# Transformer layer with differential and neighbourhood attention and a gated FFN

A Trainium2 kernel in Tile, and a series of changes to it. Each change is traced through the code, then its result is given.

The kernel computes a layer over 256 tokens: layer norm, two kinds of attention heads, an output projection, a gated feed-forward part and a last layer norm. Weights stream in by DMA as raw slab tiles, ScalarE and VectorE split them into high and low float32r parts, and TensorE sums three matmuls per product in PSUM. In the later feed-forward groups, unit pairs run as seven or eight block products, and some operands are sums or differences made ahead of time. A Python loop walks `order`, and before each step it emits loads, parts of coming pairs that a clock model finds ready (`next_part`), side tasks and the parts that `finish_parts` must supply. Slab tiles share 46 slots, other temporaries share small rings such as `s` with 4 buffers, and `taken` and `left_over` track which slab tiles still have readers to come.

## The inputs

The reference program's inputs, by name, type and shape:

~~~text
x: float32 [1, 256, 2048]
ln_in_g: float32 [2048]
ln_in_b: float32 [2048]
w_in: float32 [1, 2048, 6144]
na_rpb: float32 [1, 8, 15, 31]
lambda_q1: float32 [1, 128]
lambda_k1: float32 [1, 128]
lambda_q2: float32 [1, 128]
lambda_k2: float32 [1, 128]
diff_subln_g: float32 [1, 256]
rel_bias_table: float32 [32, 4]
w_out: float32 [1, 2048, 2048]
ln1_g: float32 [1, 2048]
ln1_b: float32 [1, 2048]
w_gate: float32 [1, 2048, 5632]
w_up: float32 [1, 2048, 5632]
w_down: float32 [1, 5632, 2048]
ln2_g: float32 [1, 2048]
ln2_b: float32 [1, 2048]
~~~

## The kernel

This version passes the check below. Parts that the changes do not touch are left out, as marked.

~~~python
from contextlib import ExitStack
import numpy as np
import concourse.bass as bass
import concourse.tile as tile
from concourse import mybir
from concourse._compat import with_exitstack
F32 = mybir.dt.float32
F32R = mybir.dt.float32r
AF = mybir.ActivationFunctionType
ALU = mybir.AluOpType
AX = mybir.AxisListType
P = 128
S = 256
D = 2048
KT = D // P
DFF = 5632
NFC = DFF // 512
KF = DFF // P
NA_H = 8
DF_H = 4
GW = 64
ALPHA = 2.0 ** 0.25
EPS = 1e-5
LAM_INIT = 0.8 - 0.6 * 1.0
QSCALE = 128.0 ** -0.5
MASKED = -1e30
ALL = slice(None)
SLACK = 1.6
BACKLOG = 3.0
SPARE = 2
URGENT = 3
NSG = 5
SLOTS = 46
SEVEN = (0, 2, 4, 6)
SEVEN_D = (range(0, 22, 2), range(0, 18, 2))
class Engine:
    def __init__(self, timed, engine, name):
        self.timed, self.engine, self.name = timed, engine, name
    def __getattr__(self, op):
# ... lines 40 to 50 left out
class Timed:
    LATENCY = dict(pe=0.2, act=0.15, dve=0.13, pool=0.1, dma=1.2)
    def __init__(self, nc):
        self.nc = nc
        self.clock = dict(pe=0.0, act=0.0, dve=0.0, pool=0.0, dma=0.7)
        self.cells = {}
        self.tensor = Engine(self, nc.tensor, "pe")
        self.scalar = Engine(self, nc.scalar, "act")
        self.vector = Engine(self, nc.vector, "dve")
        self.gpsimd = Engine(self, nc.gpsimd, "pool")
        self.sync = Engine(self, nc.sync, "sp")
    def __getattr__(self, name):
        return getattr(self.nc, name)
    def times(self, ap):
        name, dims = ap.tensor.name, list(ap.ap)
        if name not in self.cells:
            self.cells[name] = (np.zeros(64), np.zeros(64))
        at = np.array([ap.offset % dims[0][0] if dims[0][0] > 0 else 0])
        for step, num in dims[1:]:
            at = np.add.outer(at, np.arange(num) * step).ravel()
        return (*self.cells[name], np.unique(at // 64 % 64))
    def ready(self, *aps):
        return max([float(w[c].max()) for w, _, c in map(self.times, aps)], default=0.0)
    def idle(self, *aps):
        return max([float(max(w.max(), r.max())) for w, r, _ in map(self.times, aps)], default=0.0)
# ... lines 76 to 115 left out
    def follows(self, tile, last):
        self.times(tile)[1][:] = self.idle(last)
class Banks:
    def __init__(self, nc, pool, nm):
        self.nc, self.pool, self.nm = nc, pool, nm
        self.count, self.left, self.passing = 0, [], []
    def settle(self):
        self.left += self.passing
        self.passing = []
    def take(self):
        self.settle()
        t = self.pool.tile([P, 512], F32, tag="acc", name=self.nm("acc"))
        if self.count < 8:
            self.count += 1
        else:
            old = min(self.left, key=lambda b: self.nc.idle(b))
            self.left.remove(old)
            self.nc.follows(t, old)
        return t
    def side(self):
        t = self.take()
        self.passing.append(t)
        return t
    def give(self, t):
        self.left.append(t)
    def next_idle(self):
        if self.count < 8:
            return 0.0
        return min([self.nc.idle(b) for b in self.left + self.passing], default=1e9)
class Side:
    def __init__(self, nc, banks):
        self.nc, self.banks = nc, banks
        self.tasks = []
    def add(self, gen, first=False):
        task = [None, gen]
        self.tasks.insert(0 if first else len(self.tasks), task)
    def advance(self, task):
        try:
            task[0] = next(task[1])
        except StopIteration:
            self.tasks.remove(task)
    def look(self):
        for task in list(self.tasks):
            if task[0] is None:
                self.advance(task)
    def at(self, task):
        engine, aps = task[0]
        when = self.nc.ready(*aps)
        return max(when, self.banks.next_idle()) if engine == "pe" else when
# ... lines 165 to 199 left out
def layer_kernel(ctx: ExitStack, tc: tile.TileContext, A: dict, out: bass.AP):
    nc = Timed(tc.nc)
    ctx.enter_context(tc.manual_schedule())
    const = ctx.enter_context(tc.tile_pool(name="const", bufs=1))
    small = ctx.enter_context(tc.tile_pool(name="small", bufs=4))
    tmp = ctx.enter_context(tc.tile_pool(name="tmp", bufs=2))
    slab = ctx.enter_context(tc.tile_pool(name="slab", bufs=SLOTS))
    dram = ctx.enter_context(tc.tile_pool(name="dram", bufs=1, space=bass.MemoryType.DRAM))
    ps = ctx.enter_context(tc.tile_pool(name="ps", bufs=8, space=bass.MemoryType.PSUM))
    uid = [0]
    def nm(s):
        uid[0] += 1
        return f"{s}_{uid[0]}"
    taken, left_over = [], []
    def slot(shape, dt=F32):
        t = slab.tile(shape, dt, tag="slab", name=nm("sl"))
        if len(taken) + len(left_over) >= SLOTS and left_over:
            old = min(left_over, key=lambda x: nc.idle(x))
            left_over.remove(old)
            nc.follows(t, old)
        taken.append(t)
        return t
    def room():
        return SLOTS - len(taken)
    def leave(*tiles):
        for t in tiles:
            taken.remove(t)
            left_over.append(t)
    uses = {}
    def used(key, n, *tiles):
        uses[key] = uses.get(key, 0) + 1
        if uses[key] == n:
            leave(*tiles)
    rings = {}
    def ring(tag, bufs, shape=(P, 2, S), dt=F32):
        tiles = rings.setdefault(tag, [])
        tiles.append(tmp.tile(list(shape), dt, tag=tag, name=nm(tag), bufs=bufs))
        if len(tiles) > bufs:
            nc.follows(tiles[-1], tiles[-1 - bufs])
        return tiles[-1]
# ... lines 240 to 242 left out
    def chunk(ts, c):
        return ts[c // 2][:, (c % 2) * 512 : (c % 2) * 512 + 512]
    def load_x(t):
        for c in range(4):
            nc.sync.dma_start(chunk(h[t], c), A["x"][0, t * P : (t + 1) * P, c * 512 : (c + 1) * 512])
    def bcast_vec(ap):
        ts = [slot([P, 1024]) for _ in range(2)]
        for i in range(2):
            nc.gpsimd.dma_start(ts[i], ap[:, i * 1024 : (i + 1) * 1024].to_broadcast([P, 1024]))
        return ts
    units = []
    def add_group(name, ks, srcs, lhs, seven=None):
        for i, k in enumerate(ks):
            un = dict(group=name, k=k, first=i == 0, last=i == len(ks) - 1, srcs=srcs, lhs=lhs)
            un["pairs"] = seven is not None
            un["seven"] = un["pairs"] and k // 2 in seven
            units.append(un)
    W_IN = A["w_in"][0]
    W_OUT = A["w_out"][0]
    W_G = A["w_gate"][0]
    W_U = A["w_up"][0]
    W_D = A["w_down"][0]
# ... lines 265 to 269 left out
    def add_f(c):
        add_group(("f", c), range(KT), [W_G[:, c * 512 : (c + 1) * 512], W_U[:, c * 512 : (c + 1) * 512]], h1T)
# ... lines 272 to 279 left out
    U = len(units)
    raw, wh, wl = {}, {}, {}
    h_d = dram.tile([2 * P, D], F32, name="h_d")
    mid_d = dram.tile([NFC * P, 1024], F32, name="mid_d")
    def load(u):
        if u >= U:
            return
        un = units[u]
        if un["group"] == ("d", 0) and un["k"] == 24:
            for t in range(2):
                h[t] = [slot([P, 1024]) for _ in range(2)]
                for i in range(2):
                    nc.sync.dma_start(h[t][i], h_d[t * P : (t + 1) * P, i * 1024 : (i + 1) * 1024])
        if un["group"] == ("d", 0) and un["k"] % 4 == 0:
            c = un["k"] // 4
            side.drain_until(lambda: have.get(("mid whole", c), 0) == 2)
            mid_whole[c] = slot([P, 2, 4, P])
            nc.sync.dma_start(mid_whole[c], mid_d[c * P : (c + 1) * P, :])
        elif un["group"] == ("d", 1) and un["seven"] and un["k"] % 2 == 0:
            i = un["k"] // 2
            mid_pair[i] = slot([P, 2, 2, P])
            nc.sync.dma_start(
                mid_pair[i],
                mid_d[i // 2 * P : (i // 2 + 1) * P, :].rearrange("p (a b) -> p a b", b=512)[
                    :, :, i % 2 * 256 : (i % 2 + 1) * 256
                ],
            )
        r = slot([P, 1024])
        raw[u] = r
        k, srcs = units[u]["k"], units[u]["srcs"]
        w = 1024 // len(srcs)
        for i, src in enumerate(srcs):
            nc.sync.dma_start(r[:, i * w : (i + 1) * w], src[k * P : (k + 1) * P, :])
    def split_hi(u):
        wh[u] = slot([P, 1024], F32R)
        nc.scalar.activation(wh[u], raw[u], AF.Copy)
    def split_lo(u):
        wl[u] = slot([P, 1024], F32R)
        nc.vector.tensor_tensor(wl[u], raw[u], wh[u].bitcast(F32), op=ALU.subtract)
    acc = {}
    def tokens(x, t):
        return x[:, t] if len(x.shape) == 3 else x[:, t * P : (t + 1) * P]
    def mm_step(t, u):
# ... lines 323 to 328 left out
        st, sp = un["first"], un["last"]
        hi, lo = wh[u], wl[u]
        nc.tensor.matmul(a0, xh, hi[:, :512], start=st, stop=False)
        nc.tensor.matmul(a1, xh, hi[:, 512:], start=st, stop=False)
        nc.tensor.matmul(a0, xh, lo[:, :512], start=False, stop=False)
        nc.tensor.matmul(a1, xh, lo[:, 512:], start=False, stop=False)
        nc.tensor.matmul(a0, xl, hi[:, :512], start=False, stop=sp)
        nc.tensor.matmul(a1, xl, hi[:, 512:], start=False, stop=sp)
        if t == 1:
            leave(hi, lo)
            g, k = un["group"], un["k"]
            if k % 4 == 3:
                if g == "nv":
                    leave(*hT_tiles[k // 4])
                elif g == ("o", 1):
                    leave(*mixT_tiles[k // 4])
    def mm_step32(t, u, lhs):
        un = units[u]
        if un["first"]:
            acc[t] = [acc_bank() for _ in range(2)]
        for i, a in enumerate(acc[t]):
            nc.tensor.matmul(
                a, lhs[un["k"]], raw[u][:, i * 512 : (i + 1) * 512], start=un["first"], stop=un["last"]
            )
    FFN = 8 * KT
    SG = FFN + KT
    SE = SG + 2 * NSG * KT
    WARM = 14
    NF0 = 8
    NF1 = 8
    L1 = 5
    L2 = 8
    R0 = 3
    R1 = 8
    AHEAD = 7
    AHEAD_S = 38
    AHEAD_N = 16
    NPRE = 7
    NPRE_S = 11
    KEPT = 8
    stats, mv, rstd = {}, {}, {}
    def ln_chunk(key, c, src):
        if key not in stats:
            stats[key] = small.tile([P, 4, 6], F32, tag="stats", name=nm("stats"))
        nc.vector.bn_stats(stats[key][:, c, :], src)
    def rsqrt(dst, src, mul, post=None):
        nc.gpsimd.tensor_scalar(dst, src, mul, EPS, op0=ALU.mult, op1=ALU.add)
        w = dst.shape[1]
        nc.gpsimd.tensor_tensor(dst, dst, mhalf if w == 1 else mhalf.to_broadcast([P, w]), op=ALU.pow)
        if post is not None:
            nc.gpsimd.tensor_scalar(dst, dst, post, 0.0, op0=ALU.mult, op1=ALU.add)
    def ln_end(key):
        mv[key] = small.tile([P, 2], F32, tag="mv", name=nm("mv"))
        nc.vector.bn_aggr(mv[key], stats[key])
        rstd[key] = small.tile([P, 1], F32, tag="rstd", name=nm("rstd"))
        rsqrt(rstd[key], mv[key][:, 1:2], 1.0)
    def ln_scale(key, y, g):
        nc.vector.scalar_tensor_tensor(y, y, mv[key][:, 0:1], g, op0=ALU.subtract, op1=ALU.mult)
    def ln_shift(key, y, b):
        nc.vector.scalar_tensor_tensor(y, y, rstd[key], b, op0=ALU.mult, op1=ALU.add)
    def new_T(store, tiles, j):
        hi = slot([P, 4, S], F32R)
        lo = slot([P, 4, S], F32R)
        tiles[j] = (hi, lo)
        for i in range(4):
            store[4 * j + i] = (hi[:, i, :], lo[:, i, :])
    def pe_transpose4(nat):
        bk = bank()
        for i in range(4):
            nc.tensor.transpose(out=bk[:, i * P : (i + 1) * P], in_=nat[:, i * P : (i + 1) * P], identity=ident)
        return bk
    side = Side(nc, banks)
    have = {}
    hT_tiles, h1T_tiles, mid_tiles, mixT_tiles = {}, {}, {}, {}
    def evac_T(bk, hi, lo, t):
        bv = bk.rearrange("p (a b) -> p a b", b=P)
        hs, ls = hi[:, :, t * P : (t + 1) * P], lo[:, :, t * P : (t + 1) * P]
        nc.scalar.activation(hs, bv, AF.Copy)
        nc.vector.tensor_tensor(ls, bv, hs.bitcast(F32), op=ALU.subtract)
    whole = {"in": {}, "1": {}}
    def ln_side(key, t, g, b, store, tiles, n_whole):
        def apply():
            for c in range(4):
                ln_scale((key, t), chunk(h[t], c), chunk(g, c))
                ln_shift((key, t), chunk(h[t], c), chunk(b, c))
                have[key, t, c, "norm"] = 1
                yield "dve", []
        side.add(apply(), first=True)
        for c in range(4):
            while (key, t, c, "norm") not in have:
                yield None
            if t == 1 and c % 2:
                leave(g[c // 2], b[c // 2])
            yield "pe", [chunk(h[t], c)]
            if c not in tiles:
                new_T(store, tiles, c)
            bk = pe_transpose4(chunk(h[t], c))
            if key == "1":
                nc.gpsimd.dma_start(h_d[t * P : (t + 1) * P, c * 512 : (c + 1) * 512], chunk(h[t], c))
                if c % 2:
                    leave(h[t][c // 2])
                if c not in hF:
                    hF[c] = slot([P, 4, S])
                f = hF[c][:, :, t * P : (t + 1) * P]
                nc.scalar.copy(f, bk.rearrange("p (a b) -> p a b", b=P))
                have["hF", c] = have.get(("hF", c), 0) + 1
                if t == 0 and 4 * c < n_whole:
                    for i in range(4):
                        whole[key][4 * c + i] = f[:, i, :]
                    have[key, "whole", c] = 1
                side.add(part_split(key, t, c, f, tiles[c], t == 0 and 4 * c < n_whole))
                if t == 1:
                    for i in range(2):
                        side.add(more_forms(2 * c + i))
            elif t == 0 and 4 * c < n_whole:
                f = ring("nb", 2, (P, 4, P))
                nc.scalar.copy(f, bk.rearrange("p (a b) -> p a b", b=P))
                for i in range(4):
                    whole[key][4 * c + i] = f[:, i, :]
                have[key, "whole", c] = 1
                side.add(whole_split(key, c, f, tiles[c]))
            else:
                evac_T(bk, *tiles[c], t)
                have[key, t, c] = 1
    def whole_split(key, c, f, parts):
        return part_split(key, 0, c, f, parts, True)
    def part_split(key, t, c, f, parts, late):
        hi, lo = (x[:, :, t * P : (t + 1) * P] for x in parts)
        while late and (key, 1, 3) not in have:
            yield None
        yield "act", [f]
        nc.scalar.activation(hi, f, AF.Copy)
        yield "dve", [hi]
        nc.vector.tensor_tensor(lo, f, hi.bitcast(F32), op=ALU.subtract)
        have[key, t, c] = 1
        if key == "1":
            used(("hF", c), 4, hF[c])
    hF, forms, halves, form_slots = {}, {}, [], []
    def more_forms(i):
        c, k = i // 2, 2 * (i % 2)
        while have.get(("hF", c), 0) < 2:
            yield None
        yield "dve", [hF[c]]
        ab, cd = hF[c][:, k : k + 2, :P], hF[c][:, k : k + 2, P:]
        if i in SEVEN:
            n = 4
            f = ring("s", 4, (P, 4, P))
            nc.vector.tensor_tensor(f[:, 0], cd[:, 0], ab[:, 0], op=ALU.subtract)
            nc.vector.tensor_tensor(f[:, 3], cd[:, 0], cd[:, 1], op=ALU.subtract)
            nc.vector.tensor_tensor(f[:, 1], cd[:, 1], f[:, 0], op=ALU.subtract)
            nc.vector.tensor_tensor(f[:, 2], ab[:, 1], f[:, 1], op=ALU.subtract)
        else:
            n = 2
            f = ring("s", 4, (P, 4, P))
            nc.vector.tensor_tensor(f[:, :2], ab, cd, op=ALU.subtract)
        used(("hF", c), 4, hF[c])
        f = f[:, :n]
        if n == 4:
            parts = slot([P, 2, n, P], F32R)
            form_slots.append(parts)
        elif len(halves) % 2 == 0:
            halves.append(slot([P, 2, 2, 2, P], F32R))
            form_slots.append(halves[-1])
            parts = halves[-1][:, 0]
        else:
            parts = halves[-1][:, 1]
            halves.append(None)
        yield "act", [f]
        nc.scalar.activation(parts[:, 0], f, AF.Copy)
        yield "dve", [parts]
        nc.vector.tensor_tensor(parts[:, 1], f, parts[:, 0].bitcast(F32), op=ALU.subtract)
        forms[i] = [(parts[:, 0, m, :], parts[:, 1, m, :]) for m in range(n)]
        have["forms", i] = 1
    warm = ring("s", 4, (P, 512), mybir.dt.bfloat16)
    nc.vector.memset(warm, 0.0)
    tiny = const.tile([P, 1], F32, name="tiny")
    nc.scalar.activation(tiny, warm[:, :1], AF.Identity)
    gbrow = ring("nb", 2, (P, 512))
    nc.gpsimd.memset(gbrow, 0.0)
    for i, n in enumerate(("ln_in_g", "ln_in_b")):
        nc.scalar.dma_start(gbrow[i * 4 : (i + 1) * 4, :], A[n].rearrange("o (c n) -> (o c) n", n=512))
    ident = const.tile([P, P], F32, name="ident")
# ... lines 511 to 517 left out
    mhalf = const.tile([P, 1], F32, name="mhalf")
    nc.gpsimd.memset(mhalf, -0.5)
    bk = bank()
    for i in range(WARM):
        nc.tensor.matmul(bk, warm[:, :P], warm, start=True, stop=True)
    nc.clock["pe"] *= 2
    gbh = ring("o", 2, (P, 512), F32R)
    gbl = ring("o", 2, (P, 512), F32R)
    nc.scalar.activation(gbh, gbrow, AF.Copy)
    pick = const.tile([P, 8], F32R, name="pick")
# ... lines 528 to 531 left out
    def spread(i):
        rows[i] = acc_bank()
        p = pick[:, i : i + 1].to_broadcast([P, P])
        nc.tensor.matmul(rows[i], p, gbh, start=True, stop=False)
        nc.tensor.matmul(rows[i], p, gbl, start=False, stop=True)
    def spread_end(i):
        nc.scalar.copy(chunk(g_in if i < 4 else b_in, i % 4), rows[i])
        banks.give(rows.pop(i))
# ... lines 540 to 555 left out
    def ln_in_second():
        for i in range(4):
            yield "dve", [chunk(h[1], i)]
            ln_chunk(("in", 1), i, chunk(h[1], i))
        ln_end(("in", 1))
        yield "dve", [mv["in", 1]]
        yield from ln_side("in", 1, g_in, b_in, hT, hT_tiles, NF0)
        side.add(setup())
    side.add(ln_in_second())
    cap = const.tile([P, S], F32, name="cap")
    rel = const.tile([32, DF_H], F32, name="rel")
    subg = const.tile([P, 2], F32, name="subg")
    nlam = const.tile([P, 1], F32, name="nlam")
    t5 = []
    def setup():
# ... lines 571 to 582 left out
        diag = small.tile([DF_H, 512], F32, tag="diag", name="diag", bufs=1)
        nc.vector.tensor_copy(diag, bk[:DF_H, :])
        leave(onehot)
        diag_d = dram.tile([DF_H, 512], F32, name="diag_d")
# ... lines 587 to 594 left out
        lp = small.tile([P, 2, P], F32, tag="lp", name="lp", bufs=1)
        nc.vector.tensor_tensor(lp, lv[:, 0:4:2, :], lv[:, 1:4:2, :], op=ALU.mult)
        leave(lv)
        ls = const.tile([P, 2], F32, name="ls")
# ... lines 599 to 607 left out
    def split_out(dst, src):
        hi, lo = dst
        nc.scalar.activation(hi, src, AF.Copy)
        nc.vector.tensor_tensor(lo, src, hi.bitcast(F32), op=ALU.subtract)
    def mm3(out, x, y, start=True, stop=True):
        (xh, xl), (yh, yl) = x, y
        nc.tensor.matmul(out, xh, yh, start=start, stop=False)
        nc.tensor.matmul(out, xh, yl, start=False, stop=False)
        nc.tensor.matmul(out, xl, yh, start=False, stop=stop)
    def cut(parts, *index):
        return tuple(x[index] for x in parts)
# ... lines 619 to 629 left out
    def heads(name, hm):
        return cut(qk[name, hm // 4], ALL, hm % 4, ALL)
    def softmax(s, bk, bias, sums):
        mx = small.tile([P, 2], F32, tag="mx", name=nm("mx"), bufs=8)
# ... lines 634 to 662 left out
    def take(what, n):
        while free[what] < n:
            yield None
        free[what] -= n
    def diff_head(hd):
# ... lines 668 to 671 left out
        for qt in range(2):
# ... lines 673 to 681 left out
            r = small.tile([P, 2], F32, tag="sums", name=nm("sums"), bufs=8)
# ... lines 683 to 709 left out
        ms = small.tile([P, 2], F32, tag="ms", name=nm("ms"))
        for qt in range(2):
            nc.scalar.activation(o[:, qt, :], bk[:, qt * S : (qt + 1) * S], AF.Square, accum_out=ms[:, qt : qt + 1])
        rs = small.tile([P, 2], F32, tag="rs", name=nm("rs"))
# ... lines 714 to 751 left out
    def na_head(hd):
# ... lines 753 to 756 left out
        yield from take("s", 1)
        s = ring("s", 4)
        for qt in range(2):
            nc.vector.tensor_tensor(
# ... lines 761 to 765 left out
        free["nb"] += 1
        while have.get("nq", 0) < 4 or have.get("nk", 0) < 4:
            yield None
        yield "pe", [*heads("nq", hd), *heads("nk", hd)]
# ... lines 770 to 776 left out
        r = small.tile([P, 2], F32, tag="sums", name=nm("sums"), bufs=8)
# ... lines 778 to 783 left out
        free["s"] += 1
        while have.get("nv", 0) < 2:
            yield None
        yield "pe", [*pt[0], *pt[1], *vt["nv", 0], *vt["nv", 1]]
# ... lines 788 to 807 left out
    def mid_side(c, t, m):
        yield "pe", [m]
        bk = pe_transpose4(m)
        f = ring("nb", 2, (P, 512))
        nc.scalar.copy(f, bk)
        nc.gpsimd.dma_start(mid_d[c * P : (c + 1) * P, t * 512 : (t + 1) * 512], f)
        have["mid whole", c] = have.get(("mid whole", c), 0) + 1
    def mid_hi(c):
        hi, lo = mid_tiles[c] = slot([P, 2, 4, P], F32R), slot([P, 2, 4, P], F32R)
        nc.scalar.activation(hi, mid_whole[c], AF.Copy)
    def mid_lo(c):
        hi, lo = mid_tiles[c]
        nc.vector.tensor_tensor(lo, mid_whole[c], hi.bitcast(F32), op=ALU.subtract)
        used(("mid", c), 2 if any(i // 2 == c for i in SEVEN_D[0]) else 1, mid_whole[c])
        for i in range(4):
            mid[4 * c + i] = hi[:, :, i, :], lo[:, :, i, :]
        have["mid", c, 0] = have["mid", c, 1] = 1
    sums = {}
    def op(engine, fn, reads=(), after=(), early=False, takes=0):
        return dict(engine=engine, fn=fn, reads=reads, after=after, early=early, takes=takes, done=False)
    def one_parts(u):
        def lo():
            split_lo(u)
            leave(raw[u])
        return [
            op("act", lambda: split_hi(u), lambda: [raw[u]], takes=1),
            op("dve", lo, lambda: [wh[u]], (0,), takes=1),
        ]
    def seven_parts(u):
        r1, r2 = raw[u], raw[u + 1]
        s = sums[u] = {}
        def t1():
            s["t"] = slot([P, 2, 512])
            nc.vector.tensor_tensor(s["t"][:, 0], r1[:, :512], r1[:, 512:], op=ALU.add)
        def t3():
            nc.vector.tensor_tensor(s["t"][:, 1], r1[:, 512:], r2[:, 512:], op=ALU.add)
        def hi11():
            s["b11"] = slot([P, 2, 512], F32R)
            nc.scalar.activation(s["b11"][:, 0], r1[:, :512], AF.Copy)
        def lo11():
            nc.vector.tensor_tensor(s["b11"][:, 1], r1[:, :512], s["b11"][:, 0].bitcast(F32), op=ALU.subtract)
            leave(r1)
        def hi13():
            s["hi"], s["lo"] = slot([P, 2, 512], F32R), slot([P, 2, 512], F32R)
            nc.scalar.activation(s["hi"], s["t"], AF.Copy)
        def lo13():
            nc.vector.tensor_tensor(s["lo"], s["t"], s["hi"].bitcast(F32), op=ALU.subtract)
        def add(col):
            def to_t():
                nc.gpsimd.dma_start(s["t"][:, 0], r2[:, col * 512 : col * 512 + 512], accum_op=ALU.add)
            return to_t
        def hi(n):
            def f():
                s[n] = slot([P, 2, 512], F32R)
                nc.scalar.activation(s[n][:, 0], s["t"][:, 0], AF.Copy)
            return f
        def lo(n):
            def f():
                nc.vector.tensor_tensor(s[n][:, 1], s["t"][:, 0], s[n][:, 0].bitcast(F32), op=ALU.subtract)
                if n == 4:
                    leave(s["t"], r2)
            return f
        return [
            op("dve", t1, lambda: [r1], (), True, 1),
            op("dve", t3, lambda: [r1, r2], (0,), True),
            op("act", hi13, lambda: [s["t"]], (0, 1), True, 2),
            op("dve", lo13, lambda: [s["hi"]], (2,), True),
            op("pool", add(1), lambda: [s["lo"]], (3,), True),
            op("act", hi(2), lambda: [s["t"][:, 0]], (4,), True, 1),
            op("dve", lo(2), lambda: [s[2][:, 0]], (5,), True),
            op("pool", add(0), lambda: [s[2][:, 1]], (6,), True),
            op("act", hi(4), lambda: [s["t"][:, 0]], (7,), True, 1),
            op("dve", lo(4), lambda: [s[4][:, 0]], (8,), True),
            op("act", hi11, lambda: [r1], takes=1),
            op("dve", lo11, lambda: [s["b11"][:, 0]], (10,)),
            op("act", lambda: split_hi(u + 1), lambda: [r2], takes=1),
            op("dve", lambda: split_lo(u + 1), lambda: [wh[u + 1]], (12,), takes=1),
        ]
    NEEDS = [(10, 11), (12, 13), (12, 13), range(4), range(4), range(7), range(10)]
    form_tiles = {}
    def add_mid_parts(u, parts):
        i = units[u]["k"] // 2
        c, first = i // 2, units[u]["group"][1] == 0
        x = mid_whole[c][:, :, i % 2 * 2 : i % 2 * 2 + 2] if first else mid_pair[i]
        n = len(parts)
        if first and c not in mid_tiles:
            parts += [
                op("act", lambda: mid_hi(c), lambda: [x], (), True, 2),
                op("dve", lambda: mid_lo(c), lambda: [mid_tiles[c][0]], (n,), True),
            ]
            n += 2
        def total():
            f = parts[n]["f"] = slot([P, 4, P])
            nc.vector.tensor_tensor(f[:, 0], x[:, 1, 0], x[:, 0, 0], op=ALU.subtract)
            nc.vector.tensor_tensor(f[:, 3], x[:, 1, 0], x[:, 1, 1], op=ALU.subtract)
            nc.vector.tensor_tensor(f[:, 1], x[:, 1, 1], f[:, 0], op=ALU.subtract)
            nc.vector.tensor_tensor(f[:, 2], x[:, 0, 1], f[:, 1], op=ALU.subtract)
            if first:
                used(("mid", c), 2, mid_whole[c])
            else:
                leave(mid_pair[i])
        def hi():
            form_tiles[u] = slot([P, 2, 4, P], F32R)
            nc.scalar.activation(form_tiles[u][:, 0], parts[n]["f"], AF.Copy)
        def lo():
            g = form_tiles[u]
            nc.vector.tensor_tensor(g[:, 1], parts[n]["f"], g[:, 0].bitcast(F32), op=ALU.subtract)
            leave(parts[n]["f"])
            forms[u] = [(g[:, 0, m, :], g[:, 1, m, :]) for m in range(4)]
            have["forms", u] = 1
        parts += [
            op("dve", total, lambda: [x], (), True, 1),
            op("act", hi, lambda: [parts[n]["f"]], (n,), True, 1),
            op("dve", lo, lambda: [form_tiles[u][:, 0]], (n + 1,), True),
        ]
    def w_block(u, row, col):
        cols = slice(col * 512, col * 512 + 512)
        return wh[u + row][:, cols], wl[u + row][:, cols]
    def is_down(u):
        return units[u]["group"][0] == "d" and isinstance(units[u]["group"], tuple)
    def products(u):
        k = units[u]["k"]
        i = k // 2
        def x(row, t):
            return lambda: tuple(tokens(p, t) for p in units[u]["lhs"][k + row])
        def f(m):
            return lambda: forms[u if is_down(u) else i][m]
        def b(row, col):
            return lambda: w_block(u, row, col)
        def t13(m):
            return lambda: (sums[u]["hi"][:, m], sums[u]["lo"][:, m])
        def t24(n):
            return lambda: (sums[u][n][:, 0], sums[u][n][:, 1])
        a_, b_, c_, d_ = x(0, 0), x(1, 0), x(0, 1), x(1, 1)
        if units[u]["seven"]:
            def b11():
                return sums[u]["b11"][:, 0], sums[u]["b11"][:, 1]
# ... lines 945 to 973 left out
        ]
    q, part, gate = {}, {}, {}
    def take_product(u, n):
        m, x, w = products(u)[n]
        name = units[u]["group"]
        start, left, over = order_of[u, n]
        if start:
            q[m] = acc_bank()
        stop = m not in left
        (xh, xl), (yh, yl) = x(), w()
        nc.tensor.matmul(q[m], xh, yh, start=start, stop=False)
        nc.tensor.matmul(q[m], xh, yl, start=False, stop=False)
        nc.tensor.matmul(q[m], xl, yh, start=False, stop=stop)
        if over:
            k = units[u]["k"]
            s = sums.get(u)
            leave(*([wh[u], wl[u]] if s is None else [s["b11"], s["hi"], s["lo"], s[2], s[4]]), wh[u + 1], wl[u + 1])
            if u == SE - 2:
                leave(*[x for c in range(4) for x in h1T_tiles[c]], *form_slots)
            if is_down(u):
                if u in form_tiles:
                    leave(form_tiles[u])
                if name[1] == 1 and k % 4 == 2:
                    leave(*mid_tiles[k // 4])
        if is_down(u):
            down_ends(name[1], left, m)
        else:
            ffn_ends(name, left, m)
    def ffn_ends(name, left, m):
        stop = m not in left
        if not any(x in left for x in (1, 6, 7)) and 1 in q:
# ... lines 1005 to 1008 left out
            nc.vector.tensor_tensor(vw[:, 0], q[7], e[:, 1], op=ALU.add)
            part["tiles"] = e, vw
            part["q1"], part["v"], part["vw"], part["w"] = e[:, 0], e[:, 1], vw[:, 0], vw[:, 1]
            for x in (1, 6, 7):
                banks.give(q.pop(x))
        if stop and m == 2:
            block_end(name, 0, 0, q[2], part["q1"], ALU.add)
            banks.give(q.pop(2))
        elif stop and m == 3:
            nc.vector.tensor_tensor(part["w"], q[3], part["v"], op=ALU.add)
            banks.give(q.pop(3))
        elif stop and m == 5:
            block_end(name, 0, 1, q[5], part["w"], ALU.add)
            block_end(name, 1, 1, q[5], part["vw"], ALU.add)
            banks.give(q.pop(5))
        elif stop and m == 4:
            block_end(name, 1, 0, q[4], part["vw"], ALU.subtract)
            leave(*part["tiles"])
            banks.give(q.pop(4))
    def down_ends(n, left, m):
        def y(t, half):
            return chunk(h[t], 2 * n + half)
        def into(t, half, a, op, last=False):
            nc.vector.tensor_tensor(y(t, half), y(t, half), a, op=op)
            if last:
                ln_chunk(("2", t), 2 * n + half, y(t, half))
        def scaled_into(t, half, a, op):
            nc.vector.scalar_tensor_tensor(y(t, half), y(t, half), ALPHA, a, op0=ALU.mult, op1=op)
        if not any(x in left for x in (1, 5, 6, 7)) and 1 in q:
            e = slot([P, 2, 512])
            nc.scalar.copy(e[:, 0], q[1])
            nc.vector.tensor_tensor(e[:, 1], q[6], e[:, 0], op=ALU.subtract)
            scaled_into(0, 0, q[1], ALU.add)
            for t, half, op in ((0, 1, ALU.add), (1, 1, ALU.add), (1, 0, ALU.subtract)):
                scaled_into(t, half, e[:, 1], op)
            leave(e)
            into(0, 1, q[5], ALU.add)
            into(1, 1, q[5], ALU.add)
            into(1, 1, q[7], ALU.add)
            into(1, 0, q[7], ALU.subtract)
            for x in (1, 5, 6, 7):
                banks.give(q.pop(x))
        if m not in left and m in (2, 3, 4, 8):
            t, half = {2: (0, 0), 3: (0, 1), 4: (1, 0), 8: (1, 1)}[m]
            into(t, half, q[m], ALU.add, True)
            banks.give(q.pop(m))
            if n == 0 and m == 2:
                ln2["g"] = bcast_vec(A["ln2_g"])
                ln2["b"] = bcast_vec(A["ln2_b"])
            if n == 1 and m == 3:
                side.add(finish())
    def block_end(name, t, half, a, b, op):
        if name[0] == "g":
            y = gate[t, half] = ring("s", 4, (P, 512))
            nc.vector.tensor_tensor(y, a, b, op=op)
            nc.scalar.activation(y, y, AF.Silu)
        else:
            y, m = ring("o", 2, (P, 512)), gate[t, half]
            nc.vector.tensor_tensor(y, a, b, op=op)
            nc.vector.tensor_tensor(m, m, y, op=ALU.mult)
            side.add(mid_side(2 * name[1] + half, t, m))
    ln1 = {}
    ln2 = {}
    def group_end(t, name):
        a = acc.pop(t)
        group_out(t, name, a)
        for x in a:
            banks.give(x)
    def group_out(t, name, a):
        if name in ("dq", "dk", "nq", "nk"):
# ... lines 1079 to 1081 left out
            nc.vector.tensor_scalar(nat[:, 512:], a[1], sc, None, op0=ALU.mult)
            side.add(qk_side(name, t, nat), first=True)
            if t == 1 and name == "dk":
                for hd in range(DF_H):
# ... lines 1086 to 1112 left out
    def store(t, c):
        nc.sync.dma_start(out[0, t * P : (t + 1) * P, c * 512 : (c + 1) * 512], chunk(h[t], c))
    def finish():
        key = ("2", 0)
        ln_end(key)
        for c in range(4):
            y = chunk(h[0], c)
            ln_scale(key, y, chunk(ln2["g"], c))
            ln_shift(key, y, chunk(ln2["b"], c))
            store(0, c)
            yield "dve", []
    def last_finish():
# ... lines 1125 to 1129 left out
        rows = small.tile([P, P], F32, tag="rows", name="rows", bufs=1)
        nc.scalar.activation(rows, ident, AF.Copy, scale=rstd[key])
        for c, bk in enumerate(by_pe):
            y, z = chunk(h[1], c), chunk(h[1], 2 + c)
            ln_scale(key, y, chunk(ln2["g"], c))
            nc.tensor.matmul(bk, rows, y, start=False, stop=True)
            nc.scalar.copy(y, bk)
            ln_scale(key, z, chunk(ln2["g"], 2 + c))
# ... lines 1138 to 1140 left out
    def wanted(t, u, whole):
        g, k = units[u]["group"], units[u]["k"]
        if g[0] == "o":
            return "mix", k
        if g[0] == "d" and isinstance(g, tuple):
            return "mid", k // 4, t
        return "in" if u < FFN else "1", "whole" if whole else t, k // 4
    def possible(t, u, whole):
        return wanted(t, u, whole) in have
    def need(t, u, whole=False):
        side.drain_until(lambda: possible(t, u, whole))
    def steps():
        t1 = 0
        for u in range(SG):
            f = u < NF0 or FFN <= u < FFN + NF1
            yield 0, u, f
            if f:
                continue
            if u < FFN - 40:
                behind = max(1, NF0 - (u - NF0) // R0)
            elif u < FFN:
                behind = max(1, L1 - (FFN - 1 - u) // 3) if u < FFN - 1 else 0
            else:
                behind = SG - 1 - u
            while t1 <= u - behind:
                yield 1, t1, False
                t1 += 1
        for u in range(SG, U, 2):
            for n in range(4 if u >= U - L2 else len(products(u))):
                yield u, n
    def last_steps():
        side.drain_until(lambda: not side.tasks)
        for half in range(2):
            for u in range(U - L2, U, 2):
                for n in range(4 + 2 * half, 6 + 2 * half):
                    take_product(u, n)
        last_finish()
    def lhs_whole(u):
        return whole["in" if u < FFN else "1"]
    stages = {}
    def prepare(u, seven):
        if u not in stages:
            stages[u] = seven_parts(u) if seven else one_parts(u)
            if seven and is_down(u):
                add_mid_parts(u, stages[u])
        return stages[u]
    def emit_part(o):
        o["fn"]()
        o["done"] = True
    def next_part(coming, near, now):
        for p in coming:
            parts = prepare(*p)
            for o in parts:
                if o["done"] or not (o["early"] or p in near) or not all(parts[i]["done"] for i in o["after"]):
                    continue
                if o["takes"] and room() < o["takes"] + (0 if p in near else KEPT):
                    continue
                clock = nc.clock[o["engine"]]
                if clock <= now + SPARE and nc.ready(*o["reads"]()) <= max(clock, now):
                    return o
        return None
    class Step:
        def __init__(self, *what):
            if len(what) == 2:
                self.u, self.n = what
                self.kind, self.top = "product", self.u + 1
                seven = units[self.u]["seven"]
                self.parts = [(self.u, True)] if seven else [(self.u, False), (self.u + 1, False)]
            else:
                self.t, self.u, self.f = what
                self.kind, self.top = "whole" if self.f else "tile", self.u
                self.parts = [] if self.f else [(self.u, False)]
        def load(self):
            nonlocal loaded
            until = self.top + (NPRE_S if self.kind == "product" else NPRE)
            while loaded <= until and (loaded <= self.top + 3 or self.kind != "product" or room() > KEPT + 2):
                load(loaded)
                loaded += 1
        def possible(self):
            if self.kind == "product":
                k = units[self.u]["k"]
                if is_down(self.u):
                    return ("mid", k // 4, 0) in have and (k > 2 or self.n < 6 or not side.tasks)
                return ("forms", k // 2) in have and all(("1", t, k // 4) in have for t in range(2))
            return possible(self.t, self.u, self.f)
        def finish_parts(self):
            for p in self.parts:
                ops = prepare(*p)
                for o in [ops[i] for i in NEEDS[self.n]] + ops[14:] if p[1] else ops:
                    if not o["done"]:
                        emit_part(o)
        def operands(self):
            self.finish_parts()
            side.drain_until(self.possible)
            if self.kind == "product":
                _, x, w = products(self.u)[self.n]
                return [*x(), *w()]
            un = units[self.u]
            if self.f:
                return [raw[self.u], lhs_whole(self.u)[un["k"]]]
            t = self.t
            return [wh[self.u], wl[self.u], *(tokens(x, t) for x in un["lhs"][un["k"]])]
        def emit(self):
            if self.kind == "product":
                take_product(self.u, self.n)
                return
            if self.f:
                mm_step32(self.t, self.u, lhs_whole(self.u))
            else:
                mm_step(self.t, self.u)
            if units[self.u]["last"]:
                group_end(self.t, units[self.u]["group"])
# ... lines 1253 to 1256 left out
    ]:
        streams.setdefault(units[u]["group"], []).append((u, n, products(u)[n][0]))
    for stream in streams.values():
        for i, (u, n, m) in enumerate(stream):
# ... lines 1261 to 1264 left out
            )
    loaded = NPRE
    order = [Step(*what) for what in steps()]
    for i, step in enumerate(order):
        step.load()
        window = order[i : i + AHEAD_S]
        for s in window[:URGENT]:
            s.finish_parts()
        coming = list(dict.fromkeys(p for s in window for p in s.parts if p[0] in raw and (not p[1] or p[0] + 1 in raw)))
        near = {p for s in window[: AHEAD_N if step.kind == "product" else AHEAD] for p in s.parts}
        for _ in range(8):
            now = nc.clock["pe"]
            side.elementwise(now, BACKLOG)
            o = next_part(coming, near, now)
            while o is not None:
                emit_part(o)
                o = next_part(coming, near, now)
            task, when = side.best()
            main = nc.ready(*step.operands()) if step.possible() else 1e9
# ... lines 1284 to 1289 left out
_INS = ['x', 'ln_in_g', 'ln_in_b', 'w_in', 'na_rpb', 'lambda_q1', 'lambda_k1', 'lambda_q2', 'lambda_k2',
# ... lines 1291 to 1304 left out
def kernel(**inputs):
# ... lines 1306 to 1314 left out
    for name, a in given.items():
# ... lines 1316 to 1318 left out
        args[name] = nc.dram_tensor(f"in_{name}_dram", a.shape, _mybir.dt.from_np(a.dtype), kind="ExternalInput").ap()
    out = nc.dram_tensor("out_0_dram", (1, S, D), F32, kind="ExternalOutput").ap()
# ... lines 1321 to 1325 left out
~~~

## The check

Each version is built for the chip and then run in the instruction-level simulator with its race detector on. The run must end, and the outputs must be finite and agree with the reference within bounds. A version can fail by a data race (a PSUM bank conflict among them), a semaphore race, a deadlock, NaN or inf, wrong values, a read of memory that it has not written, or a refusal by the build. The simulator fills memory that was never written with NaN and refuses most reads of bytes that still belong to an earlier tile. Tile gives a tile its slot at its first write; tiles of one tag take their slots in the order in which the code first writes them, while other ready work may be reordered; a deadlock over slots is found when the kernel is built.

## Change 1, to the kernel above

~~~diff
--- before.py
+++ after.py
@@ -897,7 +897,7 @@
             ]
             n += 2
         def total():
-            f = parts[n]["f"] = slot([P, 4, P])
+            f = parts[n]["f"] = ring("s", 4, (P, 4, P))
             nc.vector.tensor_tensor(f[:, 0], x[:, 1, 0], x[:, 0, 0], op=ALU.subtract)
             nc.vector.tensor_tensor(f[:, 3], x[:, 1, 0], x[:, 1, 1], op=ALU.subtract)
             nc.vector.tensor_tensor(f[:, 1], x[:, 1, 1], f[:, 0], op=ALU.subtract)
@@ -912,12 +912,11 @@
         def lo():
             g = form_tiles[u]
             nc.vector.tensor_tensor(g[:, 1], parts[n]["f"], g[:, 0].bitcast(F32), op=ALU.subtract)
-            leave(parts[n]["f"])
             forms[u] = [(g[:, 0, m, :], g[:, 1, m, :]) for m in range(4)]
             have["forms", u] = 1
         parts += [
-            op("dve", total, lambda: [x], (), True, 1),
-            op("act", hi, lambda: [parts[n]["f"]], (n,), True, 1),
+            op("dve", total, lambda: [x], (), True),
+            op("act", hi, lambda: [parts[n]["f"]], (n,), True),
             op("dve", lo, lambda: [form_tiles[u][:, 0]], (n + 1,), True),
         ]
     def w_block(u, row, col):
~~~

The change moves the difference tile `f` in `total` from a slab slot to the four-buffer ring `s`, and drops its `leave` and the `takes` counts of `total` and `hi`. Two things are to be checked: whether every earlier `s` tile's last reader, `gate` tiles included, can run before `total` writes its buffer, and whether `hi` always gets a slab slot for `form_tiles[u]` without waiting on later-ordered work.

`block_end` opens four `s` tiles per gate group, `gate[t, half]` for two `t` and two `half`, and the ring has 4 buffers. Their last readers belong to the paired up group: `nc.vector.tensor_tensor(m, m, y, op=ALU.mult)`, then the transposes of `m` in `mid_side`. That multiply needs a closed sum, so it is emitted among the up group's last products.

`total` is `early` and depends on no other part. `next_part` scans `order[i : i + AHEAD_S]`, 38 steps, and loads may reach `u + 12`, so the first `("d", 0)` pair becomes eligible with five pairs of the last up group (8 + 7 + 8 + 7 + 8 = 38 steps) unfinished. Its input `mid_whole[0]` is loaded with `raw[SE]` from data of the first up group. `total` therefore enters the vector queue, which the Trainium skill's PSUM page calls strict FIFO, ahead of the multiplies. It needs one `s` buffer; four of four hold gates; each gate needs a multiply behind `total`. The circle is closed.

`hi` reads `f`, so its slab slot is never asked for.

Verdict: it deadlocks.

Result: the version deadlocked.

~~~text
DeadlockException: Deadlock detected!
Tile s_1524_7467 (needed by I-7468, InstTensorTensor from kernel.py::41) is waiting for a slot of tag 's' of pool 'tmp' (bufs=4); all of that tag's slots are held by s_1478_7278, s_1481_7299, s_1482_7302, s_1483_7311.
If the tiles on a line above must be live at the same time, raise bufs= for their tag or give some of them another tag.
  line 1320, in kernel: with _tile.TileContext(nc) as tc:
~~~

## Change 2, to the kernel above

~~~diff
--- before.py
+++ after.py
@@ -365,7 +365,6 @@
     AHEAD_N = 16
     NPRE = 7
     NPRE_S = 11
-    KEPT = 8
     stats, mv, rstd = {}, {}, {}
     def ln_chunk(key, c, src):
         if key not in stats:
@@ -823,16 +822,13 @@
             mid[4 * c + i] = hi[:, :, i, :], lo[:, :, i, :]
         have["mid", c, 0] = have["mid", c, 1] = 1
     sums = {}
-    def op(engine, fn, reads=(), after=(), early=False, takes=0):
-        return dict(engine=engine, fn=fn, reads=reads, after=after, early=early, takes=takes, done=False)
+    def op(engine, fn, reads=(), after=(), early=False):
+        return dict(engine=engine, fn=fn, reads=reads, after=after, early=early, done=False)
     def one_parts(u):
         def lo():
             split_lo(u)
             leave(raw[u])
-        return [
-            op("act", lambda: split_hi(u), lambda: [raw[u]], takes=1),
-            op("dve", lo, lambda: [wh[u]], (0,), takes=1),
-        ]
+        return [op("act", lambda: split_hi(u), lambda: [raw[u]]), op("dve", lo, lambda: [wh[u]], (0,))]
     def seven_parts(u):
         r1, r2 = raw[u], raw[u + 1]
         s = sums[u] = {}
@@ -868,20 +864,20 @@
                     leave(s["t"], r2)
             return f
         return [
-            op("dve", t1, lambda: [r1], (), True, 1),
-            op("dve", t3, lambda: [r1, r2], (0,), True),
-            op("act", hi13, lambda: [s["t"]], (0, 1), True, 2),
+            op("dve", t1, lambda: [r1], (), True),
+            op("dve", t3, lambda: [r1, r2], (), True),
+            op("act", hi13, lambda: [s["t"]], (0, 1), True),
             op("dve", lo13, lambda: [s["hi"]], (2,), True),
             op("pool", add(1), lambda: [s["lo"]], (3,), True),
-            op("act", hi(2), lambda: [s["t"][:, 0]], (4,), True, 1),
+            op("act", hi(2), lambda: [s["t"][:, 0]], (4,), True),
             op("dve", lo(2), lambda: [s[2][:, 0]], (5,), True),
             op("pool", add(0), lambda: [s[2][:, 1]], (6,), True),
-            op("act", hi(4), lambda: [s["t"][:, 0]], (7,), True, 1),
+            op("act", hi(4), lambda: [s["t"][:, 0]], (7,), True),
             op("dve", lo(4), lambda: [s[4][:, 0]], (8,), True),
-            op("act", hi11, lambda: [r1], takes=1),
+            op("act", hi11, lambda: [r1]),
             op("dve", lo11, lambda: [s["b11"][:, 0]], (10,)),
-            op("act", lambda: split_hi(u + 1), lambda: [r2], takes=1),
-            op("dve", lambda: split_lo(u + 1), lambda: [wh[u + 1]], (12,), takes=1),
+            op("act", lambda: split_hi(u + 1), lambda: [r2]),
+            op("dve", lambda: split_lo(u + 1), lambda: [wh[u + 1]], (12,)),
         ]
     NEEDS = [(10, 11), (12, 13), (12, 13), range(4), range(4), range(7), range(10)]
     form_tiles = {}
@@ -892,7 +888,7 @@
         n = len(parts)
         if first and c not in mid_tiles:
             parts += [
-                op("act", lambda: mid_hi(c), lambda: [x], (), True, 2),
+                op("act", lambda: mid_hi(c), lambda: [x], (), True),
                 op("dve", lambda: mid_lo(c), lambda: [mid_tiles[c][0]], (n,), True),
             ]
             n += 2
@@ -916,8 +912,8 @@
             forms[u] = [(g[:, 0, m, :], g[:, 1, m, :]) for m in range(4)]
             have["forms", u] = 1
         parts += [
-            op("dve", total, lambda: [x], (), True, 1),
-            op("act", hi, lambda: [parts[n]["f"]], (n,), True, 1),
+            op("dve", total, lambda: [x], (), True),
+            op("act", hi, lambda: [parts[n]["f"]], (n,), True),
             op("dve", lo, lambda: [form_tiles[u][:, 0]], (n + 1,), True),
         ]
     def w_block(u, row, col):
@@ -1193,8 +1189,6 @@
             for o in parts:
                 if o["done"] or not (o["early"] or p in near) or not all(parts[i]["done"] for i in o["after"]):
                     continue
-                if o["takes"] and room() < o["takes"] + (0 if p in near else KEPT):
-                    continue
                 clock = nc.clock[o["engine"]]
                 if clock <= now + SPARE and nc.ready(*o["reads"]()) <= max(clock, now):
                     return o
@@ -1213,7 +1207,7 @@
         def load(self):
             nonlocal loaded
             until = self.top + (NPRE_S if self.kind == "product" else NPRE)
-            while loaded <= until and (loaded <= self.top + 3 or self.kind != "product" or room() > KEPT + 2):
+            while loaded <= until:
                 load(loaded)
                 loaded += 1
         def possible(self):
~~~

The change removes `KEPT`, all `takes` counts and the `room()` tests in `next_part` and `Step.load`, and drops `t3`'s dependence on `t1`. Two things are to be checked: whether each new slab tile's buffer can be freed by work ordered ahead of its first write, given the unthrottled loads and early parts, and whether `t1` always creates `s["t"]` before `t3` writes to it.

In a product step `Step.load` now always runs to `u + 12`, and every loaded seven-product pair in the 38-step window may open early tiles. Take `("d", 0)` at k = 22. `mid_tiles` for c = 0 to 6 hold 14 slots, since they leave only in `("d", 1)`. The reloaded `h` holds 4. Pair 22 holds its 4 split tiles, and pair 24 holds 8 with its form tile. Raws 26 to 34 are 9, `mid_whole[7]` and `mid_whole[8]` are 2. That makes 41 of 46.

Splitting pair 26, which is near, adds two, and pair 28's early parts want `s["t"]`, `hi`, `lo`, `s[2]`, `s[4]`, two mid tiles, `f` and `form_tiles[u]`: eleven tiles against five slots, while only `s["t"]`, `f` and `mid_whole[7]` come back on the way. A `nc.scalar.activation` among them meets 46 held tiles. Pairs 22 and 24 are freed by products emitted behind it, raws 26 to 34 by their own later splits, `h` and `mid_tiles` by still later work. Slab tiles are first written in code order, so those splits cannot pass it, and nothing ordered ahead returns a slot.

`t1` precedes `t3` in the list, on the same engine and with fewer reads, so `s["t"]` exists; that place holds.

Verdict: it deadlocks.

Result: the version deadlocked.

~~~text
DeadlockException: Deadlock detected!
Tile sl_1732_8375 (needed by I-8376, InstActivation from kernel.py::41) is waiting for a slot of tag 'slab' of pool 'slab' (bufs=46); all of that tag's slots are held by sl_1528_7478, sl_1529_7479, sl_1549_7575, sl_1550_7576, sl_1570_7673, sl_1571_7674, sl_1614_7840, sl_1615_7841, sl_1631_7916, sl_1632_7917, sl_1654_8017, sl_1655_8018, sl_1659_8054, sl_1660_8055, sl_1661_8058, sl_1662_8059, sl_1680_8144, sl_1681_8145, sl_1689_8172, sl_1693_8200, sl_1694_8202, sl_1701_8237, sl_1702_8238, sl_1703_8245, sl_1704_8251, sl_1705_8257, sl_1707_8261, sl_1710_8268, sl_1711_8269, sl_1715_8300, sl_1716_83 [cut]
If the tiles on a line above must be live at the same time, raise bufs= for their tag or give some of them another tag.
  line 1315, in kernel: with _tile.TileContext(nc) as tc:
~~~

## Change 3, to the kernel above

~~~diff
--- before.py
+++ after.py
@@ -829,10 +829,7 @@
         def lo():
             split_lo(u)
             leave(raw[u])
-        return [
-            op("act", lambda: split_hi(u), lambda: [raw[u]], takes=1),
-            op("dve", lo, lambda: [wh[u]], (0,), takes=1),
-        ]
+        return [op("act", lambda: split_hi(u), lambda: [raw[u]]), op("dve", lo, lambda: [wh[u]], (0,))]
     def seven_parts(u):
         r1, r2 = raw[u], raw[u + 1]
         s = sums[u] = {}
@@ -868,20 +865,20 @@
                     leave(s["t"], r2)
             return f
         return [
-            op("dve", t1, lambda: [r1], (), True, 1),
-            op("dve", t3, lambda: [r1, r2], (0,), True),
-            op("act", hi13, lambda: [s["t"]], (0, 1), True, 2),
+            op("dve", t1, lambda: [r1], (), True),
+            op("dve", t3, lambda: [r1, r2], (), True),
+            op("act", hi13, lambda: [s["t"]], (0, 1), True),
             op("dve", lo13, lambda: [s["hi"]], (2,), True),
             op("pool", add(1), lambda: [s["lo"]], (3,), True),
-            op("act", hi(2), lambda: [s["t"][:, 0]], (4,), True, 1),
+            op("act", hi(2), lambda: [s["t"][:, 0]], (4,), True),
             op("dve", lo(2), lambda: [s[2][:, 0]], (5,), True),
             op("pool", add(0), lambda: [s[2][:, 1]], (6,), True),
-            op("act", hi(4), lambda: [s["t"][:, 0]], (7,), True, 1),
+            op("act", hi(4), lambda: [s["t"][:, 0]], (7,), True),
             op("dve", lo(4), lambda: [s[4][:, 0]], (8,), True),
-            op("act", hi11, lambda: [r1], takes=1),
+            op("act", hi11, lambda: [r1]),
             op("dve", lo11, lambda: [s["b11"][:, 0]], (10,)),
-            op("act", lambda: split_hi(u + 1), lambda: [r2], takes=1),
-            op("dve", lambda: split_lo(u + 1), lambda: [wh[u + 1]], (12,), takes=1),
+            op("act", lambda: split_hi(u + 1), lambda: [r2]),
+            op("dve", lambda: split_lo(u + 1), lambda: [wh[u + 1]], (12,)),
         ]
     NEEDS = [(10, 11), (12, 13), (12, 13), range(4), range(4), range(7), range(10)]
     form_tiles = {}
@@ -892,7 +889,7 @@
         n = len(parts)
         if first and c not in mid_tiles:
             parts += [
-                op("act", lambda: mid_hi(c), lambda: [x], (), True, 2),
+                op("act", lambda: mid_hi(c), lambda: [x], (), True),
                 op("dve", lambda: mid_lo(c), lambda: [mid_tiles[c][0]], (n,), True),
             ]
             n += 2
~~~

The change removes the `takes` counts from `one_parts`, `seven_parts` and the `mid_hi` part, and drops `t3`'s dependence on `t1`. Two things are to be checked: whether the slab tiles that these parts write without a `room()` test always find a buffer that earlier-ordered work frees, and whether `t1` always creates `s["t"]` before `t3` writes to it.

`slot` appends every tile to `taken` whether or not its part carries `takes`, so the unchanged test in `Step.load` still counts them. In a product step, past `self.top + 3` a load needs `room() > 10`, and parts exist only for loaded units. At `("d", 0)`, k = 22, 14 mid tiles, 4 of `h`, pair 22's 4 and pair 24's 8 make 30. Raws 26 and 27, `mid_whole[7]` with raw 28, then raws 29 and 30 bring 36, and `room()` of 10 stops the loads. Opening everything behind them adds two for pair 26, `t`, `hi`, `lo`, 2 and 4 for pair 28, and two mid tiles: 45 of 46. `total` and `hi` keep their own test.

`t1` stands before `t3` in the list, both are `early`, on `dve`, with `()` as `after`, and neither now has `takes`. `t3` is chosen only if `nc.ready(r1, r2)` passes, and then `nc.ready(r1)` passes for `t1`, which `next_part` returns first. `range(4)` in `NEEDS` also emits `t1` first, so `s["t"]` exists.

Verdict: it passes the check.

Result: the version passed the check.
